# A change to a kernel

A Trainium2 kernel in Tile for eight cores. Each change is traced through the code before it is run; then its result is given, and at the end why.

## The inputs

From the reference program:

~~~python
D_MODEL = 1024
BATCH = 1
SEQ = 512
DEPTH = 2
N_EVEN = (DEPTH + 1) // 2
N_ODD = DEPTH // 2
ROPE_THETA = 10000.0
BLOCK = 128
NORM_EPS = 1e-5
RET_HEADS = 8
RET_DK = D_MODEL // RET_HEADS
RET_DV = D_MODEL // RET_HEADS
RET_QK_WIDTH = RET_HEADS * RET_DK
RET_WIDTH = RET_HEADS * RET_DV
LRU_WIDTH = D_MODEL
LRU_BLOCKS = 8
LRU_BLOCK_DIM = LRU_WIDTH // LRU_BLOCKS
CONV_WIDTH = 4
LRU_C = 8.0
DIFF_HEADS = 8
DIFF_DH = D_MODEL // DIFF_HEADS
DIFF_DV = 2 * DIFF_DH
DIFF_QK_WIDTH = 2 * DIFF_HEADS * DIFF_DH
DIFF_WIDTH = DIFF_HEADS * DIFF_DV
EVEN_IN = 3 * RET_QK_WIDTH + RET_WIDTH + 2 * LRU_WIDTH
EVEN_MIX = RET_WIDTH + LRU_WIDTH
ODD_IN = 2 * DIFF_QK_WIDTH + 2 * DIFF_WIDTH
ODD_MIX = DIFF_WIDTH
DEEPNORM_ALPHA = (2.0 * DEPTH) ** 0.25
DEEPNORM_BETA = (8.0 * DEPTH) ** -0.25
kernel_name = "hybrid_retention_rglru_diffattn_deepnorm"
~~~

The reference program's inputs, by name, type and shape, before any split over the cores:

~~~text
x: bfloat16 [1, 512, 1024]
ev_w_in: bfloat16 [1, 1024, 6144]
ev_conv_w: bfloat16 [1, 4, 1024]
ev_conv_b: bfloat16 [1, 1024]
ev_gate_a_w: bfloat16 [1, 8, 128, 128]
ev_gate_a_b: bfloat16 [1, 1024]
ev_gate_x_w: bfloat16 [1, 8, 128, 128]
ev_gate_x_b: bfloat16 [1, 1024]
ev_lru_lambda: bfloat16 [1, 1024]
ev_ret_gn_g: bfloat16 [1, 1024]
ev_ret_gn_b: bfloat16 [1, 1024]
ev_w_out: bfloat16 [1, 2048, 1024]
ev_ln_g: bfloat16 [1, 1024]
ev_ln_b: bfloat16 [1, 1024]
od_w_in: bfloat16 [1, 1024, 8192]
od_lambda_q1: bfloat16 [1, 128]
od_lambda_k1: bfloat16 [1, 128]
od_lambda_q2: bfloat16 [1, 128]
od_lambda_k2: bfloat16 [1, 128]
od_subln_g: bfloat16 [1, 256]
od_w_out: bfloat16 [1, 2048, 1024]
od_ln_g: bfloat16 [1, 1024]
od_ln_b: bfloat16 [1, 1024]
~~~

## The kernel

This version passes the check below. Lines that stand in the diff are not repeated here, as marked.

~~~python
import math
import ml_dtypes
import numpy as np
import concourse.bass as bass
from concourse import mybir
BF = mybir.dt.bfloat16
F32 = mybir.dt.float32
F16 = mybir.dt.float16
FR = mybir.dt.float32r
I32 = mybir.dt.int32
ALU = mybir.AluOpType
ACT = mybir.ActivationFunctionType
AX = mybir.AxisListType
G8 = [list(range(8))]
ALPHA = 4.0 ** 0.25
LINIT = 0.8 - 0.6 * math.exp(-0.3)
EPS = 1e-5
TINY = 2.0 ** -64
SCALE = 128.0 ** -0.5
MAGIC = float(0x5F3759DF)
C8 = ("core_a", "core_b", "hbm")
def input_shard_spec():
    v = (None, C8)
    return {
        "ev_conv_w": (None, None, C8),
        "ev_conv_b": v,
        "ev_gate_a_w": (None, C8, None, None),
        "ev_gate_a_b": v,
        "ev_gate_x_w": (None, C8, None, None),
        "ev_gate_x_b": v,
        "ev_lru_lambda": v,
        "ev_ret_gn_g": v,
        "ev_ret_gn_b": v,
    }
def _tables():
    s = np.arange(512, dtype=np.float64)
    f = 10000.0 ** (-np.arange(64, dtype=np.float64) / 64)
# ... lines 38 to 44 stand in the diff
    mask = np.where(k <= q, 0.0, -1e30)
    ident = np.eye(128)
    pair = np.where(q % 32 == k % 32, 1.0 / 1024, 0.0)
    hi = np.float32(ml_dtypes.bfloat16(ALPHA))
    lo = np.float32(ml_dtypes.bfloat16(ALPHA - hi))
    asel = np.zeros((128, 2, 2, 32))
    for a in range(2):
        for t in range(32):
            asel[a * 32 + t, a, 0, t] = hi
            asel[a * 32 + t, a, 1, t] = lo
    pack = np.concatenate([ident, mask, perm, pair, asel.reshape(128, 128)], 1).astype(ml_dtypes.bfloat16)
    lg = np.log(1.0 - 2.0 ** (-5.0 - np.arange(8.0)))
    rel = np.arange(512)[None, :] - np.arange(128)[:, None]
    dec = np.where(rel[None] >= 0, np.exp(lg[:, None, None] * np.maximum(rel, 0)[None]), 0.0) * SCALE
    rows = np.zeros((4, 384))
    for j in range(4):
        rows[j, j * 32:(j + 1) * 32] = 1.0
    rows[0, 128:256] = -1.0
    rows[1, 128:256] = 1.0
    rows[0, 256:384] = 1.0
    return pack, trig, dec.astype(np.float16), rows.astype(ml_dtypes.bfloat16)
def kernel(tc, ins, outs):
    nc = tc.nc
    out = outs[0]
    pack_np, trig_np, dec_np, rows_np = _tables()
    pack_d = nc.inline_tensor(pack_np, name="packtab")
    trig_d = nc.inline_tensor(trig_np, name="trigtab")
    dec_d = nc.inline_tensor(dec_np, name="dectab")
    rows_d = nc.inline_tensor(rows_np, name="rowstab")
    pid = nc.sync.partition_id()
    V, S, T, P, SP = nc.vector, nc.scalar, nc.tensor, nc.gpsimd, nc.sync
    with (
        tc.sbuf_pool(name="sb", bufs=1) as sb,
        tc.sbuf_pool(name="wk", bufs=2) as wk,
        tc.psum_pool(name="ps", bufs=2) as ps,
    ):
        def mm(shape=(128, 512), dt=F32):
            return ps.tile(list(shape), dt, name="mm", tag="mm", bufs=2)
        def tp(shape=(128, 512), dt=F32):
            return ps.tile(list(shape), dt, name="tp", tag="tp", bufs=3)
        def sp_(shape=(128, 512), dt=F32):
            return ps.tile(list(shape), dt, name="s", tag="s", bufs=3)
# ... lines 87 to 95 stand in the diff
                         (P, 8, "ev_ret_gn_g"), (P, 9, "ev_ret_gn_b")):
# ... lines 97 to 118 stand in the diff
        for i, nm in enumerate(["ev_ln_g", "ev_ln_b", "od_ln_g", "od_ln_b"]):
            P.dma_start(out=lnr[:, i, :], in_=ins[nm][:, :].rearrange("o (h c) -> (o h) c", h=4))
        lqk = sb.tile([2, 2, 128], BF, name="lqk")
        for i, nm in enumerate(["od_lambda_q1", "od_lambda_q2"]):
            P.dma_start(out=lqk[i:i + 1, 0, :], in_=ins[nm][:, :])
        for i, nm in enumerate(["od_lambda_k1", "od_lambda_k2"]):
            P.dma_start(out=lqk[i:i + 1, 1, :], in_=ins[nm][:, :])
        slr = sb.tile([1, 256], BF, name="slr")
        P.dma_start(out=slr[:], in_=ins["od_subln_g"][:, :])
# ... lines 128 to 162 stand in the diff
        P.tensor_scalar(ah[:, 2, :], ident, ALPHA - hi, None, ALU.mult)
        identh = ah[:, 0, :]
        wz = sb.tile([128, 512], BF, name="wz")
        V.memset(wz[:], 0.0)
        for _ in range(2):
            wp = mm()
            for i in range(4):
                T.matmul(wp[:], lhsT=wz[:, 0:128], rhs=wz[:], start=i == 0, stop=i == 3)
        xT = sb.tile([128, 8, 512], BF, name="xT")
        pc = sb.tile([128, 10], F32, name="pc")
        diag = sb.tile([128, 4, 128], BF, name="diag")
        hp = sb.tile([128, 12], F32, name="hp")
        conv_b, lamc = pc[:, 4:5], pc[:, 7:8]
        def transpose_x(t2):
            for k2 in range(4):
                xp = tp((128, 2, 2, 128), BF)
                for k in range(2):
                    for t in range(2):
                        T.transpose(xp[:, k, t, :], x_sb[:, t2 * 2 + t, (k2 * 2 + k) * 128:(k2 * 2 + k + 1) * 128], ident)
                dst = xT[:, k2 * 2:k2 * 2 + 2, t2 * 256:(t2 + 1) * 256]
                src = xp[:].rearrange("p k t f -> p k (t f)")
                if k2 % 2:
# ... lines 185 to 220 stand in the diff
            S.activation(y, v, ACT.Ln, bias=bias)
            return S.activation(y, y, ACT.Exp, scale=-0.5)
# ... lines 223 to 243 stand in the diff
            T.matmul(gx_ps[:], lhsT=gw[:, 1, :], rhs=xc[:], start=True, stop=True)
            ta = sb.tile([128, 512], F32, name="ta")
# ... lines 246 to 261 stand in the diff
                for t_ in tanhs:
                    after(pre, t_)
# ... lines 264 to 274 stand in the diff
                    S.activation(tz[:, c], tz[:, c], ACT.Ln)
                    S.activation(tz[:, c], tz[:, c], ACT.Exp, scale=0.5)
                (V if a == 0 else P).tensor_tensor(u[:, c], u[:, c], tz[:, c], ALU.mult)
                V.tensor_tensor_scan(hl[:, c], av[:, c], u[:, c], 0.0 if a == 0 else hl[:, 255:256], ALU.mult, ALU.add)
                P.tensor_tensor(mix[a][:, :, 1, :], hl[:, c].rearrange("p (s t) -> p s t", t=32),
                                sgf[:, 1, c].rearrange("p (s t) -> p s t", t=32), ALU.mult)
# ... lines 281 to 294 stand in the diff
            if dve:
                V.tensor_tensor(dst, ra[:], r[:], ALU.add)
            else:
                S.activation(dst, r[:], ACT.Copy, scale=scale)
            yield
        def warm(n):
# ... lines 301 to 317 stand in the diff
            for t in range(2):
                for k in range(8):
                    last = T.matmul(p_[:, t, :], lhsT=xT[:, k, (2 * a + t) * 128:(2 * a + t + 1) * 128], rhs=ew[:, 2, k, :],
                             start=k == 0, stop=k == 7)
            S.copy(vce[:, 2 * a:2 * a + 2, :], p_[:])
            return last
        def retain(a):
            qT = kq[a][:, 1, :]
            st = wk.tile([128, 4, 256], FR, name="st")
            nj = 2 * a + 2
            for j in range(nj):
                n = 128 if j == nj - 1 else 256
                o = 256 - n
                s_ps = sp_()
                T.matmul(s_ps[:, 0:n], lhsT=kq[j // 2][:, 0, (j % 2) * 128:(j % 2 + 1) * 128], rhs=qT[:, o:256], start=True, stop=True)
                d0 = a * 256 + o - j * 128
                i_ = V.tensor_tensor(st[:, j, o:256], s_ps[:, 0:n], dec[:, d0:d0 + n], ALU.mult)
            sts.append(i_)
            yield
            ret = tp((128, 2, 128))
            st6 = wk.tile([128, 2, 6], F32, name="st6")
            mv = wk.tile([128, 2, 2], F32, name="mv")
            for i in range(2):
                for j in range(2 * a + i + 1):
                    T.matmul(ret[:, i, :], lhsT=st[:, j, i * 128:(i + 1) * 128], rhs=vce[:, j, :], start=j == 0, stop=j == 2 * a + i)
            for i in range(2):
                V.bn_stats(st6[:, i, :], ret[:, i, :])
                V.bn_aggr(mv[:, i, :], st6[:, i, :])
            rs = wk.tile([128, 2], F32, name="rs")
            act_rsqrt(rs[:], mv[:, :, 1], epst[:])
            rn = wk.tile([128, 2, 128], F16, name="rn")
            for i in range(2):
                i_ = V.tensor_scalar(rn[:, i, :], ret[:, i, :], mv[:, i, 0:1], rs[:, i:i + 1], ALU.subtract, ALU.mult)
            rns.append(i_)
            yield
            rt = tp((128, 256), F16)
            for i in range(2):
                T.transpose(rt[:, i * 128:(i + 1) * 128], rn[:, i, :], identh)
            rg = wk.tile([128, 256], F32, name="rg")
# ... lines 357 to 369 stand in the diff
            first = None
            for n, (b, r) in enumerate(order):
                if n == 8:
                    yield
                for q in range(4):
                    i_ = T.matmul(z[q * 32:(q + 1) * 32, :], lhsT=m[:, r, b, :], rhs=wo(b, r)[:, q * 256:(q + 1) * 256],
                                  start=False, stop=n == len(order) - 1, tile_position=(0, q * 32))
                    if n == 0 and q == 0:
                        res.append(i_)
        def act_rsqrt2(y, v, scale):
            l_ = S.activation(y, v, ACT.Ln, scale=scale, bias=epst[:])
            e_ = S.activation(y, y, ACT.Exp, scale=-0.5)
            return l_, e_
        def layer_norm(z, gi, dst, res):
            sq = wk.tile([128, 256], BF, name="sq")
            sv = wk.tile([128, 2], F32, name="sv")
            S.activation(sq[:], z[:], ACT.Square, accum_out=sv[:, 1:2])
            V.reduce_sum(sv[:, 0:1], z[:], axis=AX.X)
            yield
            pm = tp((128, 2))
            T.matmul(pm[:], lhsT=pairm[:], rhs=sv[:], start=True, stop=True)
            q4 = wk.tile([128, 4], F32, name="q4")
            V.tensor_copy(q4[:, 0:2], pm[:])
            V.scalar_tensor_tensor(q4[:, 2:3], q4[:, 0:1], q4[:, 0:1], q4[:, 1:2], ALU.mult, ALU.subtract)
            res.extend(act_rsqrt2(q4[:, 3:4], q4[:, 2:3], -1.0))
            zc = wk.tile([128, 256], F32, name="zc")
            V.scalar_tensor_tensor(zc[:], z[:], q4[:, 0:1], lng[:, gi, :], ALU.subtract, ALU.mult)
            V.scalar_tensor_tensor(dst, zc[:], q4[:, 3:4], lng[:, gi + 1, :], ALU.mult, ALU.add)
# ... lines 398 to 414 stand in the diff
            for j in range(2):
                T.transpose(htp[:, j * 4:(j + 1) * 4, :].rearrange("p q t -> p (q t)"), hown[a][:, j * 128:(j + 1) * 128], identh)
            hTo = wk.tile([128, 8, 32], F16, name="hTo")
            S.copy(hTo[:], htp[:])
            with tc.collective(replica_groups=G8, shared_outs=[hT[a][:]], sems=1, stream=a) as cc:
                inc = cc.remote_dma_broadcast_einops(hT[a][:], hTo[:], remote_sem=cc.sems[0], repeat="R p k t -> S p k R t")
                cc.wait_inc(cc.sems[0], inc, acquire=[hT[a][:]])
            yield
        sync = mybir.DependencyClass.Sync
        ln1, ln2 = [], []
        kt = lambda k: (k % 2) * 4 + k // 2
        kTo = sb.tile([128, 2, 512], FR, name="kTo")
        qTo = [sb.tile([128, 2, 256], FR, name=f"qTo{a}") for a in range(2)]
        v2 = sb.tile([128, 4, 256], BF, name="v2")
        gate = sb.tile([128, 4, 256], F32, name="gate")
        mx2 = [sb.tile([128, 8, 2, 32], BF, name=f"mx2{a}") for a in range(2)]
        rmx2 = [sb.tile([128, 8, 2, 32], BF, name=f"rmx2{a}") for a in range(2)]
        def odd_k(a, i, dst):
            p_ = mm((128, 2, 256))
            first = None
            for h in range(2):
                for k in range(8):
                    i_ = T.matmul(p_[:, h, :], lhsT=ow[:, k, i, h * 128:(h + 1) * 128], rhs=hT[a][:, kt(k)].rearrange("p r t -> p (r t)"),
# ... lines 438 to 446 stand in the diff
            for k in range(8):
                if k == 4:
                    yield
                T.matmul(p_[:].rearrange("p a b -> p (a b)"), lhsT=hT[a][:, kt(k), 4 * (t % 2):4 * (t % 2) + 4].rearrange("p r t -> p (r t)"),
                         rhs=ow[:, k, 2:4, :].rearrange("p a b -> p (a b)"), start=k == 0, stop=k == 7)
            th = wk.tile([128, 256], F32, name="th2")
            with tc.issue_after(tset.ins):
                i_ = S.activation(th[:], p_[:, 1, :], ACT.Tanh, scale=0.5)
            S.copy(v2[:, t, :], p_[:, 0, :])
            tanhs.append(i_)
            yield
            V.scalar_tensor_tensor(gate[:, t, :], th[:], 1.0, p_[:, 1, :], ALU.add, ALU.mult)
            P.tensor_tensor(gate[:, t, :], gate[:, t, :], sgr[:], ALU.mult)
            yield
        def soft(t, res):
            n = (t + 1) * 128
            both = []
            if t < 2:
                s_ps = sp_((128, 2, 256))
                sv = [s_ps[:, h, 0:n] for h in range(2)]
            else:
                sv = [sp_()[:, 0:n] for h in range(2)]
            m4 = wk.tile([128, 3, 2], F32, name="m4")
            for h in range(2):
                T.matmul(sv[h], lhsT=qTo[t // 2][:, h, (t % 2) * 128:(t % 2 + 1) * 128], rhs=kTo[:, h, 0:n], start=True, stop=False)
                T.matmul(sv[h][:, t * 128:n], lhsT=ident, rhs=mask, start=False, stop=True)
            if t < 2:
                V.reduce_max(m4[:, 0, :], s_ps[:, :, 0:n], axis=AX.X, negate=True)
            p_ = wk.tile([128, 2, 512], BF, name="p")
            for h in range(2):
                if t >= 2:
                    V.reduce_max(m4[:, 0, h:h + 1], sv[h], axis=AX.X, negate=True)
                S.activation(p_[:, h, 0:n], sv[h], ACT.Exp, bias=m4[:, 0, h:h + 1], accum_out=m4[:, 1, h:h + 1])
            dg = wk.tile([128, 2, 128], BF, name="dg")
            for h in range(2):
                V.reciprocal(m4[:, 2, h:h + 1], m4[:, 1, h:h + 1])
                V.tensor_scalar(dg[:, h, :], ident, m4[:, 2, h:h + 1], None if h == 0 else nlam[:], ALU.mult, *(() if h == 0 else (ALU.mult,)))
            yield
            w_ps = tp()
            for b in range(t + 1):
                for h in range(2):
                    T.matmul(w_ps[:, b * 128:(b + 1) * 128], lhsT=p_[:, h, b * 128:(b + 1) * 128], rhs=dg[:, h, :], start=h == 0, stop=h == 1)
            wT = wk.tile([128, 512], BF, name="wT")
            V.tensor_copy(wT[:, 0:n], w_ps[:, 0:n])
            res.append(wT)
            yield
        def attend(ts, wTs):
            a, m = ts[0] // 2, len(ts)
            o = tp((128, m, 256))
            sq = wk.tile([128, 256], BF, name="sq")
            o4 = wk.tile([128, 4, 2], F32, name="o4")
            for i, t in enumerate(ts):
                for b in range(t + 1):
                    T.matmul(o[:, i, :], lhsT=wTs[i][:, b * 128:(b + 1) * 128], rhs=v2[:, b, :], start=b == 0, stop=b == t)
            for i in range(m):
                S.activation(sq[:], o[:, i, :], ACT.Square, accum_out=o4[:, 0, i:i + 1])
            y = o4[:, 1, 0:m]
            if a == 0:
                vv, t_ = o4[:, 2, 0:m], o4[:, 3, 0:m]
                V.tensor_scalar(vv, o4[:, 0, 0:m], 1.0 / 256, EPS, ALU.mult, ALU.add)
                V.tensor_scalar(y.bitcast(I32), vv.bitcast(I32), -0.5, MAGIC, ALU.mult, ALU.add)
                for _ in range(2):
                    V.tensor_tensor(t_, y, y, ALU.mult)
                    V.scalar_tensor_tensor(t_, t_, -0.5, vv, ALU.mult, ALU.mult)
                    V.scalar_tensor_tensor(y, t_, 1.5, y, ALU.add, ALU.mult)
            else:
                with tc.issue_after(tset2.ins):
                    act_rsqrt2(y, o4[:, 0, 0:m], 1.0 / 256)
            on = wk.tile([128, m, 256], BF, name="on")
            for i, t in enumerate(ts):
                V.scalar_tensor_tensor(on[:, i, :], o[:, i, :], o4[:, 1, i:i + 1], gate[:, t, :], ALU.mult, ALU.mult)
            yield
            for i, t in enumerate(ts):
                ot = tp((128, 2, 4, 32), BF)
                for e in range(2):
                    T.transpose(ot[:, e].rearrange("p s t -> p (s t)"), on[:, i, e * 128:(e + 1) * 128], ident)
                S.copy(mx2[a][:, (t % 2) * 4:(t % 2) * 4 + 4].rearrange("p s e t -> p e s t"), ot[:])
            yield
        ov = out[0].rearrange("(a r t) (q c) -> a q t r c", a=2, t=32, q=4)
        def odd_out(a):
            z = zbank()
            for c in range(2):
                T.matmul(z[:], lhsT=ah[:, 1 + c, :], rhs=hown[a][:], start=c == 0, stop=False)
            yield from out_proj(z, rmx2[a], lambda b, r: wo2[r // 2][:, (r % 2) * 2 + b, :],
                                [(b, r) for r in range(8) for b in range(2)], [])
            oown = wk.tile([128, 256], BF, name="oown")
            with tc.issue_after(tset2.ins):
                yield from layer_norm(z, 2, oown[:], ln2)
            yield
            oall = oboth[:, a]
            with tc.collective(replica_groups=G8, shared_outs=[oall], sems=4, stream=a) as cc:
                inc = [cc.remote_dma_broadcast_einops(oall[h * 32:(h + 1) * 32], oown[h * 32:(h + 1) * 32, :],
                                                      remote_sem=cc.sems[h], repeat="R p f -> S p R f") for h in range(4)]
                for h in range(4):
                    cc.wait_inc(cc.sems[h], inc[h], acquire=[oall[h * 32:(h + 1) * 32]])
# ... lines 542 to 573 stand in the diff
                ls = sb.tile([2, 2], F32, name="ls")
                lsb = sb.tile([2, 128], F32, name="lsb")
                nlam = sb.tile([128, 1], F32, name="nlam")
                sgr = sb.tile([128, 256], F32, name="sgr")
# ... lines 578 to 609 stand in the diff
            next(q0)
            next(q0)
            next(k0)
            tset = S.preload_act_table_set("exp_and_others")
            for l_ in ln1:
                after(tset, l_)
            v = [odd_vg(t) for t in range(4)]
            ws = []
            f = [soft(t, ws) for t in range(4)]
            next(v[0])
            next(q0)
            next(v[0])
            next(v[0])
            next(f[0])
            next(v[1])
            next(v[1])
            next(v[1])
            next(f[1])
            next(k1)
            next(k1)
            next(f[0])
            next(f[1])
            next(q1)
            next(q1)
            next(k1)
            a0 = attend((0, 1), ws)
            next(a0)
            next(v[2])
            next(q1)
            next(v[2])
            next(f[2])
            next(v[3])
# ... lines 642 to 648 stand in the diff
            next(v[2])
            next(f[3])
            next(v[3])
            a1 = [attend((t,), [ws[t]]) for t in (2, 3)]
            next(a1[0])
            next(a1[1])
            g0, g1 = odd_out(0), odd_out(1)
# ... lines 656 to 662 stand in the diff
            warm(3)
            next(g1)
            next(g1)
            next(g1)
            next(g1)
~~~

## The check

Each version is built for the chip and then run in the instruction-level simulator with its race detector on. The run must end, and the outputs must be finite and agree with the reference within bounds. A version can fail by a data race, a semaphore race, a deadlock, NaN or inf, wrong values, a read of memory that it has not written, or a refusal by the build. The simulator fills memory that was never written with NaN and refuses most reads of bytes that still belong to an earlier tile. Tile gives a tile its slot at its first write; tiles of one tag take their slots in the order in which the code first writes them, while other ready work may be reordered; a deadlock over slots is found when the kernel is built.

## Change 1, to the kernel above

~~~diff
--- before.py
+++ after.py
@@ -38,7 +38,7 @@
     ang = f[:, None] * s[None, :]
     cos = np.concatenate([np.cos(ang), np.cos(ang)], 0)
     sin = np.concatenate([np.sin(ang), -np.sin(ang)], 0)
-    trig = np.concatenate([cos, sin], 1).astype(np.float16)
+    trig = np.concatenate([cos[:, :256], sin[:, :256], cos[:, 256:], sin[:, 256:]], 1).astype(np.float16)
     perm = np.zeros((128, 128))
     perm[np.arange(128), (np.arange(128) + 64) % 128] = 1.0
     q, k = np.arange(128)[:, None], np.arange(128)[None, :]
@@ -87,9 +87,7 @@
         x_sb = sb.tile([128, 4, 1024], BF, name="x_sb", tag="big")
         pack = sb.tile([128, 640], BF, name="pack")
         ident, mask = pack[:, 0:128], pack[:, 128:256]
-        S.dma_start(out=pack[:], in_=pack_d[:, :])
-        for t in range(4):
-            (S if t == 2 else SP).dma_start(out=x_sb[:, t, :], in_=ins["x"][0, t * 128:(t + 1) * 128, :])
+        S.dma_start(out=pack[:, 0:128], in_=pack_d[:, 0:128])
         S.preload_act_table_set("natural_log_exp_and_others")
         prow = sb.tile([10, 128], BF, name="prow")
         for e, r, nm in ((S, 7, "ev_lru_lambda"), (P, 4, "ev_conv_b"), (P, 5, "ev_gate_a_b"), (P, 6, "ev_gate_x_b"),
@@ -97,22 +95,32 @@
             e.dma_start(out=prow[r:r + 1, :], in_=ins[nm][:, :])
         S.dma_start(out=prow[0:4, :], in_=ins["ev_conv_w"][0])
         gw = sb.tile([128, 2, 128], BF, name="gw")
-        S.dma_start(out=gw[:, 0, :], in_=ins["ev_gate_a_w"][0, 0])
-        S.dma_start(out=gw[:, 1, :], in_=ins["ev_gate_x_w"][0, 0])
         ew = sb.tile([128, 6, 8, 128], BF, name="ew")
         ewin = ins["ev_w_in"][0].rearrange("(k p) e -> p k e", p=128)
         def load_ew(i):
             SP.dma_start(out=ew[:, i], in_=ewin[:, :, bass.ds(pid * 128 + i * 1024, 128)])
+        trig = sb.tile([128, 2, 2, 256], F16, name="trig")
+        def load_x(t):
+            SP.dma_start(out=x_sb[:, t, :], in_=ins["x"][0, t * 128:(t + 1) * 128, :])
+        def load_trig(a):
+            SP.dma_start(out=trig[:, a], in_=trig_d[:, a * 512:(a + 1) * 512].rearrange("p (c f) -> p c f", c=2))
+        load_x(0)
+        load_x(1)
         load_ew(4)
+        load_x(2)
+        load_x(3)
         load_ew(3)
+        SP.dma_start(out=gw[:, 0, :], in_=ins["ev_gate_a_w"][0, 0])
+        SP.dma_start(out=gw[:, 1, :], in_=ins["ev_gate_x_w"][0, 0])
         load_ew(5)
         load_ew(1)
-        trig = sb.tile([128, 1024], F16, name="trig")
-        SP.dma_start(out=trig[:], in_=trig_d[:, :])
+        load_trig(0)
         load_ew(0)
         load_ew(2)
         dec = sb.tile([128, 512], F16, name="dec")
         SP.dma_start(out=dec[:], in_=dec_d[bass.ds(pid, 1), :, :].rearrange("o p f -> (o p) f"))
+        SP.dma_start(out=pack[:, 128:640], in_=pack_d[:, 128:640])
+        load_trig(1)
         rows = sb.tile([4, 384], BF, name="rows")
         P.dma_start(out=rows[:], in_=rows_d[:, :])
         lnr = sb.tile([4, 4, 256], BF, name="lnr")
@@ -128,35 +136,23 @@
         xown = sb.tile([64, 1024], BF, name="xown")
         for a in range(2):
             SP.dma_start(out=xown[a * 32:(a + 1) * 32, :], in_=ins["x"][0, bass.ds(pid * 32 + a * 256, 32), :])
-        wo1 = [sb.tile([128, 4, 1024], BF, name=f"wo1{j}", tag=f"wo1{j}") for j in range(4)]
-        w1v = ins["ev_w_out"][0].rearrange("(k p) e -> p k e", p=128)
-        for j in (2, 3, 0, 1):
-            for i in range(4):
-                SP.dma_start(out=wo1[j][:, i, :], in_=w1v[:, j * 4 + i, :])
+        wo1 = sb.tile([128, 2, 1024], BF, name="wo1")
+        for b in (1, 0):
+            SP.dma_start(out=wo1[:, b, :], in_=ins["ev_w_out"][0, bass.ds(pid * 128 + b * 1024, 128), :])
         ow = sb.tile([128, 8, 4, 256], BF, name="ow")
-        pre_ow, pre_w2 = {}, {}
+        pre_ow = {}
         owin = ins["od_w_in"][0].rearrange("(k p) e -> p k e", p=128)
         for i in (1, 0, 2, 3):
             for k in (0, 4):
                 pre_ow.setdefault(i, []).append(SP.dma_start(out=ow[:, k:k + 4, i, :], in_=owin[:, k:k + 4, bass.ds(pid * 256 + i * 2048, 256)]))
-        wo2 = [sb.tile([128, 4, 1024], BF, name=f"wo2{j}", tag=f"wo1{j}" if j > 1 else f"wo2{j}") for j in range(4)]
-        w2v = ins["od_w_out"][0].rearrange("(k p) e -> p k e", p=128)
-        for j in range(4):
-            for i in range(4):
-                pre_w2[j, i] = SP.dma_start(out=wo2[j][:, i, :], in_=w2v[:, j * 4 + i, :])
         cr = sb.tile([128, 2, 128], FR, name="cr")
         P.tensor_copy(cr[:, 0, :], ident)
         P.tensor_copy(cr[:, 1, :], pack[:, 256:384])
         identr, permr = cr[:, 0, :], cr[:, 1, :]
         pairm = sb.tile([128, 128], F32, name="pairm")
-        npairm = sb.tile([128, 128], F32, name="npairm")
-        one1 = sb.tile([1, 129], F32, name="one1")
-        P.memset(one1[:, 0:128], 1.0)
-        P.memset(one1[:, 128:129], EPS)
         P.tensor_copy(pairm[:], pack[:, 384:512])
         asel = pack[0:64, 512:640].rearrange("p (a c t) -> p a c t", a=2, c=2)
         ah = sb.tile([128, 3, 128], F16, name="ah")
-        P.tensor_scalar(npairm[:], pack[:, 384:512], -1.0, None, ALU.mult)
         hi = float(np.float16(ALPHA))
         P.tensor_copy(ah[:, 0, :], ident)
         P.tensor_scalar(ah[:, 1, :], ident, hi, None, ALU.mult)
@@ -185,36 +181,24 @@
                     S.copy(dst, src)
                 else:
                     V.tensor_copy(dst, src)
-        transpose_x(0)
-        transpose_x(1)
-        pps = tp((128, 10), BF)
-        T.transpose(pps[:], prow[:], ident[0:10, 0:10])
-        V.tensor_copy(pc[:], pps[:])
-        for k in range(4):
-            V.tensor_scalar(diag[:, k, :], ident, pc[:, k:k + 1], None, ALU.mult)
-        V.scalar_tensor_tensor(hp[:, 0:1], lamc, -1.0, lamc, ALU.mult, ALU.min)
-        S.activation(hp[:, 1:2], hp[:, 0:1], ACT.Exp)
-        sp_ln = S.activation(hp[:, 2:3], hp[:, 1:2], ACT.Ln, bias=1.0)
-        with tc.issue_after(sp_ln.ins):
-            S.preload_act_table_set("exp_and_others")
-        V.tensor_scalar(hp[:, 3:4], lamc, -1.0, 0.0, ALU.mult, ALU.max)
-        V.tensor_tensor(hp[:, 2:3], hp[:, 2:3], hp[:, 3:4], ALU.add)
-        V.tensor_scalar(hp[:, 4:5], hp[:, 2:3], 4.0, None, ALU.mult)
-        V.tensor_scalar(hp[:, 5:6], hp[:, 2:3], -4.0, None, ALU.mult)
-        V.tensor_scalar(hp[:, 6:7], hp[:, 2:3], -8.0, None, ALU.mult)
-        V.tensor_scalar(hp[:, 7:9], pc[:, 5:7], 0.5, None, ALU.mult)
-        V.tensor_scalar(hp[:, 9:11], pc[:, 8:10], 0.5, None, ALU.mult)
-        def rsqrt(*cols):
-            w = [(wk.tile([128, 2], F32, name=f"nt{i}"), y, v) for i, (y, v) in enumerate(cols)]
-            for t, y, v in w:
-                V.tensor_scalar(y.bitcast(I32), v.bitcast(I32), -0.5, MAGIC, ALU.mult, ALU.add)
-            for t, y, v in w:
-                V.tensor_scalar(t[:, 1:2], v, -0.5, None, ALU.mult)
-            for _ in range(2):
-                for t, y, v in w:
-                    V.tensor_scalar(t[:, 0:1], y, y, t[:, 1:2], ALU.mult, ALU.mult)
-                for t, y, v in w:
-                    V.scalar_tensor_tensor(y, t[:, 0:1], 1.5, y, ALU.add, ALU.mult)
+        def small_params():
+          pps = tp((128, 10), BF)
+          T.transpose(pps[:], prow[:], ident[0:10, 0:10])
+          V.tensor_copy(pc[:], pps[:])
+          for k in range(4):
+              V.tensor_scalar(diag[:, k, :], ident, pc[:, k:k + 1], None, ALU.mult)
+          V.scalar_tensor_tensor(hp[:, 0:1], lamc, -1.0, lamc, ALU.mult, ALU.min)
+          S.activation(hp[:, 1:2], hp[:, 0:1], ACT.Exp)
+          sp_ln = S.activation(hp[:, 2:3], hp[:, 1:2], ACT.Ln, bias=1.0)
+          with tc.issue_after(sp_ln.ins):
+              S.preload_act_table_set("exp_and_others")
+          V.tensor_scalar(hp[:, 3:4], lamc, -1.0, 0.0, ALU.mult, ALU.max)
+          V.tensor_tensor(hp[:, 2:3], hp[:, 2:3], hp[:, 3:4], ALU.add)
+          V.tensor_scalar(hp[:, 4:5], hp[:, 2:3], 4.0, None, ALU.mult)
+          V.tensor_scalar(hp[:, 5:6], hp[:, 2:3], -4.0, None, ALU.mult)
+          V.tensor_scalar(hp[:, 6:7], hp[:, 2:3], -8.0, None, ALU.mult)
+          V.tensor_scalar(hp[:, 7:9], pc[:, 5:7], 0.5, None, ALU.mult)
+          V.tensor_scalar(hp[:, 9:11], pc[:, 8:10], 0.5, None, ALU.mult)
         epst = sb.tile([128, 1], F32, name="epst")
         V.memset(epst[:], EPS)
         def act_rsqrt(y, v, bias):
@@ -223,21 +207,32 @@
         def after(later, earlier, cls=mybir.DependencyClass.NoSync):
             tc.add_manual_dep(later.ins, earlier.ins.name, mybir.DependencyInfo(cls, mybir.DependencyReason.DATA), reason="order")
         mix = [sb.tile([128, 8, 2, 32], BF, name=f"mix{a}") for a in range(2)]
-        rmix = [sb.tile([128, 8, 2, 32], BF, name=f"rmix{a}") for a in range(2)]
+        part = [sb.tile([128, 8, 256], BF, name=f"part{a}") for a in range(2)]
+        rpart_ = sb.tile([128, 2, 8, 256], BF, name="rpart", tag="wo23")
+        rpart = [rpart_[:, a] for a in range(2)]
         tanhs, rns, sts = [], [], []
         sgf = sb.tile([128, 2, 512], F32, name="sgf")
-        def lru():
+        xb = sb.tile([128, 515], BF, name="xb")
+        V.memset(xb[:, 0:3], 0.0)
+        def proj_xb(a):
+            p_ = mm((128, 256))
+            for k in range(8):
+                T.matmul(p_[:], lhsT=ew[:, 4, k, :], rhs=xT[:, k, a * 256:a * 256 + 256], start=k == 0, stop=k == 7)
+            V.tensor_copy(xb[:, 3 + a * 256:259 + a * 256], p_[:])
+        def silu(i, w):
             p_ = mm()
             for k in range(8):
-                T.matmul(p_[:], lhsT=ew[:, 4, k, :], rhs=xT[:, k, :], start=k == 0, stop=k == 7)
-            xb = sb.tile([128, 515], BF, name="xb")
-            V.memset(xb[:, 0:3], 0.0)
-            V.tensor_copy(xb[:, 3:515], p_[:])
+                T.matmul(p_[:], lhsT=ew[:, w, k, :], rhs=xT[:, k, :], start=k == 0, stop=k == 7)
+            th = wk.tile([128, 512], F32, name="th", tag="th")
+            tanhs.append(S.activation(th[:], p_[:], ACT.Tanh, scale=0.5))
+            V.scalar_tensor_tensor(sgf[:, i, :], th[:], 1.0, p_[:], ALU.add, ALU.mult)
+        def lru():
             xc_ps = sp_()
             for k in range(4):
                 T.matmul(xc_ps[:], lhsT=diag[:, k, :], rhs=xb[:, k:k + 512], start=k == 0, stop=k == 3)
             xc = sb.tile([128, 512], BF, name="xc")
             S.activation(xc[:], xc_ps[:], ACT.Identity, bias=conv_b)
+            silu(0, 3)
             ga_ps = sp_()
             T.matmul(ga_ps[:], lhsT=gw[:, 0, :], rhs=xc[:], start=True, stop=True)
             gx_ps = sp_()
@@ -246,16 +241,10 @@
             ti = sb.tile([128, 512], BF, name="ti")
             S.activation(ta[:], ga_ps[:], ACT.Tanh, bias=hp[:, 7:8], scale=0.5)
             S.activation(ti[:], gx_ps[:], ACT.Tanh, bias=hp[:, 8:9], scale=0.5)
+            silu(1, 5)
             av = sb.tile([128, 512], F32, name="av")
             a2 = sb.tile([128, 512], F32, name="a2")
             tz = sb.tile([128, 512], F32, name="tz")
-            for i, w in enumerate((3, 5)):
-                p_ = mm()
-                for k in range(8):
-                    T.matmul(p_[:], lhsT=ew[:, w, k, :], rhs=xT[:, k, :], start=k == 0, stop=k == 7)
-                th = wk.tile([128, 512], F32, name="th", tag="th")
-                tanhs.append(S.activation(th[:], p_[:], ACT.Tanh, scale=0.5))
-                V.scalar_tensor_tensor(sgf[:, i, :], th[:], 1.0, p_[:], ALU.add, ALU.mult)
             pre = S.activation(tz[:], ta[:], ACT.Tanh, bias=hp[:, 4:5], scale=hp[:, 4:5])
             with tc.issue_after(pre.ins):
                 pre = S.preload_act_table_set("natural_log_exp_and_others")
@@ -264,11 +253,11 @@
             u = sb.tile([128, 512], F32, name="u")
             V.scalar_tensor_tensor(u[:], ti[:], 1.0, xc[:], ALU.add, ALU.mult)
             hl = sb.tile([128, 512], F32, name="hl")
-            with tc.issue_after(pre.ins):
-                S.activation(a2[:], ta[:], ACT.Exp, bias=hp[:, 6:7], scale=hp[:, 6:7])
-                S.activation(av[:], ta[:], ACT.Exp, bias=hp[:, 5:6], scale=hp[:, 5:6])
             def half(a):
                 c = slice(a * 256, a * 256 + 256)
+                with tc.issue_after(pre.ins):
+                    S.activation(a2[:, c], ta[:, c], ACT.Exp, bias=hp[:, 6:7], scale=hp[:, 6:7])
+                    S.activation(av[:, c], ta[:, c], ACT.Exp, bias=hp[:, 5:6], scale=hp[:, 5:6])
                 V.scalar_tensor_tensor(tz[:, c], a2[:, c], 1.0, tz[:, c], ALU.add, ALU.mult)
                 (V if a == 0 else P).tensor_scalar(tz[:, c], tz[:, c], 0.0625, TINY, ALU.mult, ALU.max)
                 with tc.issue_after(pre.ins):
@@ -281,14 +270,15 @@
             return half
         vce = sb.tile([128, 4, 128], FR, name="vce")
         kq = []
-        def rope(p_, dst, cs, dve, scale=1.0):
-            yield
-            ra = wk.tile([128, 2, 256], FR, name="ra")
-            rb = wk.tile([128, 2, 256], FR, name="rb")
-            V.tensor_tensor(ra[:], p_[:], trig[:, None, cs].broadcast_to([128, 2, 256]), ALU.mult)
-            V.tensor_tensor(rb[:], p_[:], trig[:, None, cs.start + 512:cs.stop + 512].broadcast_to([128, 2, 256]), ALU.mult)
-            yield
-            r = tp((128, 2, 256))
+        def rope(p_, dst, a, dve, scale=1.0):
+            yield
+            n = p_.shape[1]
+            ra = wk.tile([128, n, 256], FR, name="ra", tag=f"ra{n}")
+            rb = wk.tile([128, n, 256], FR, name="rb", tag=f"rb{n}")
+            V.tensor_tensor(ra[:], p_[:], trig[:, None, a, 0, :].broadcast_to([128, n, 256]), ALU.mult)
+            V.tensor_tensor(rb[:], p_[:], trig[:, None, a, 1, :].broadcast_to([128, n, 256]), ALU.mult)
+            yield
+            r = tp((128, n, 256))
             if not dve:
                 T.matmul(r[:], lhsT=identr, rhs=ra[:], start=True, stop=False)
             T.matmul(r[:], lhsT=permr, rhs=rb[:], start=dve, stop=True)
@@ -301,17 +291,13 @@
             d = sp_()
             for i in range(n):
                 T.matmul(d[:], lhsT=wz[:, 0:128], rhs=wz[:], start=i == 0, stop=i == n - 1)
-        def even_kq(a):
-            cs = slice(a * 256, a * 256 + 256)
-            p_ = mm((128, 2, 256))
-            for j, w in enumerate((1, 0)):
-                if j:
-                    yield
-                for k in range(8):
-                    T.matmul(p_[:, j, :], lhsT=ew[:, w, k, :], rhs=xT[:, k, cs], start=k == 0, stop=k == 7)
-            d = sb.tile([128, 2, 256], FR, name=f"kq{a}")
-            kq.append(d)
-            yield from rope(p_, d[:], cs, a == 0)
+        for a in range(2):
+            kq.append(sb.tile([128, 2, 256], FR, name=f"kq{a}"))
+        def even_kq(a, j):
+            p_ = mm((128, 1, 256))
+            for k in range(8):
+                T.matmul(p_[:, 0, :], lhsT=ew[:, (1, 0)[j], k, :], rhs=xT[:, k, a * 256:a * 256 + 256], start=k == 0, stop=k == 7)
+            yield from rope(p_, kq[a][:, j:j + 1, :], a, a == 0)
         def even_v(a):
             cs = slice(a * 256, a * 256 + 256)
             p_ = mm((128, 2, 128))
@@ -357,13 +343,13 @@
             S.activation(rg[:], rt[:], ACT.Identity, scale=hp[:, 9:10], bias=hp[:, 10:11])
             V.tensor_tensor(mix[a][:, :, 0, :], rg[:].rearrange("p (s t) -> p s t", t=32),
                             sgf[:, 0, a * 256:a * 256 + 256].rearrange("p (s t) -> p s t", t=32), ALU.mult)
-            a2a(a, mix[a], rmix[a])
             yield
         def a2a(a, src, dst):
-            with tc.collective(replica_groups=G8, shared_outs=[dst[:]], sems=1, stream=a) as cc:
-                inc = cc.remote_dma_broadcast_einops(dst[:].rearrange("p r b t -> p r (b t)"), src[:].rearrange("p s b t -> p s (b t)"),
-                                                     remote_sem=cc.sems[0], rearrange="R p S f -> S p R f")
-                cc.wait_inc(cc.sems[0], inc, acquire=[dst[:]])
+            with tc.collective(replica_groups=G8, shared_outs=[dst], sems=1, stream=a) as cc:
+                inc = cc.remote_dma_broadcast_einops(dst, src, remote_sem=cc.sems[0], rearrange="R p S f -> S p R f")
+                cc.wait_inc(cc.sems[0], inc, acquire=[dst])
+        def a2a_mix(a):
+            a2a(a, mx2[a][:].rearrange("p s b t -> p s (b t)"), rmx2[a][:].rearrange("p r b t -> p r (b t)"))
         def zbank():
             return ps.tile([128, 256], F32, name="z", tag="mm", bufs=2)
         def out_proj(z, m, wo, order, res):
@@ -398,17 +384,34 @@
         hown = [sb.tile([128, 256], F16, name=f"hown{a}") for a in range(2)]
         hT = [sb.tile([128, 8, 8, 32], F16, name=f"hT{a}") for a in range(2)]
         def even_out(a):
+            zs = [mm((128, 2, 256)) if c < 2 else sp_((128, 2, 256)) for c in range(4)]
+            for b in (1, 0):
+                for r in range(8):
+                    for q in range(4):
+                        T.matmul(zs[r // 2][q * 32:(q + 1) * 32, r % 2, :], lhsT=mix[a][:, r, b, :], rhs=wo1[:, b, q * 256:(q + 1) * 256],
+                                 start=b == 1, stop=b == 0, tile_position=(0, q * 32))
+                if b:
+                    yield
+            for c in range(4):
+                dst, src = part[a][:, 2 * c:2 * c + 2, :], zs[c][:]
+                if c % 2:
+                    S.copy(dst, src)
+                else:
+                    V.tensor_copy(dst, src)
+            a2a(a, part[a][:], rpart[a])
+            yield
             z = zbank()
             for c in range(2):
                 for q in range(4):
                     T.matmul(z[q * 32:(q + 1) * 32, :], lhsT=asel[:, a, c, :], rhs=xown[:, q * 256:(q + 1) * 256],
                              start=c == 0, stop=False, tile_position=(0, q * 32))
-            first = []
-            for _ in out_proj(z, rmix[a], lambda b, r: wo1[b * 2 + r // 4][:, r % 4, :], [(b, r) for b in (1, 0) for r in range(8)], first):
-                pass
+            first = None
+            for r in range(8):
+                i_ = T.matmul(z[:], lhsT=ident, rhs=rpart[a][:, r, :], start=False, stop=r == 7)
+                first = first or i_
             if a == 0:
-                for d in pre_ow[1] + pre_ow[0]:
-                    after(d, first[0], sync)
+                for d in pre_ow[2] + pre_ow[3]:
+                    after(d, first, sync)
             yield from layer_norm(z, 0, hown[a][:], ln1)
             yield
             htp = tp((128, 8, 32), F16)
@@ -438,9 +441,9 @@
                                   start=k == 0, stop=k == 7)
                     first = first or i_
             if i == 1:
-                for d in (pre_ow[2] + pre_ow[3]) if a == 0 else list(pre_w2.values()):
-                    after(d, first, sync)
-            yield from rope(p_, dst, slice(a * 256, a * 256 + 256), a == 0 and i == 1, SCALE if i == 0 else 1.0)
+                if a == 1:
+                    load_w2(first)
+            yield from rope(p_, dst, a, a == 0 and i == 1, SCALE if i == 0 else 1.0)
         def odd_vg(t):
             a = t // 2
             p_ = mm((128, 2, 256))
@@ -542,32 +545,45 @@
             for q in range(4):
                 (SP if q % 2 == 0 or a == 0 else S).dma_start(out=ov[a, q], in_=oall[q * 32:(q + 1) * 32])
             yield
-        half = lru()
+        wo2 = []
+        def load_w2(gate_):
+            wo2.extend(sb.tile([128, 4, 1024], BF, name=f"wo2{j}", tag=f"wo2{j}") for j in range(4))
+            w2v = ins["od_w_out"][0].rearrange("(k p) e -> p k e", p=128)
+            for j in range(4):
+                for i in range(4):
+                    after(SP.dma_start(out=wo2[j][:, i, :], in_=w2v[:, j * 4 + i, :]), gate_, sync)
         with tc.manual_schedule(engines={mybir.EngineType.PE}):
-            p0, p1 = even_kq(0), even_kq(1)
+            kr = [[even_kq(a, j) for j in range(2)] for a in range(2)]
             r0, r1, e0, e1 = retain(0), retain(1), even_out(0), even_out(1)
             k0, q0 = odd_k(0, 1, kTo[:, :, 0:256]), odd_k(0, 0, qTo[0][:])
             k1, q1 = odd_k(1, 1, kTo[:, :, 256:512]), odd_k(1, 0, qTo[1][:])
-            next(p0)
-            next(p0)
+            transpose_x(0)
+            proj_xb(0)
+            small_params()
+            transpose_x(1)
+            proj_xb(1)
+            half = lru()
+            next(kr[0][0])
+            next(kr[0][0])
+            next(kr[0][1])
+            next(kr[0][1])
+            next(kr[0][0])
             even_v(0)
-            next(p0)
-            next(p0)
-            next(p1)
+            next(kr[0][1])
+            next(kr[1][0])
             next(r0)
-            next(p1)
+            next(kr[1][0])
+            next(kr[1][1])
             next(r0)
             half(0)
+            next(kr[1][1])
             even_v(1)
-            warm(5)
-            with tc.issue_after(rns[0].ins):
-                next(p1)
+            next(kr[1][0])
+            next(kr[1][1])
+            next(e0)
             next(r0)
-            warm(3)
-            next(p1)
-            warm(2)
+            next(e0)
             next(r1)
-            warm(2)
             with tc.issue_after(sts[1].ins):
                 half(1)
                 lp = sb.tile([2, 128], F32, name="lp")
@@ -578,32 +594,26 @@
                 lng = sb.tile([128, 4, 256], BF, name="lng")
                 P.tensor_copy(lsb[:], rows[0:2, 128:256])
                 P.tensor_tensor(lp[:], lqk[:, 0, :], lqk[:, 1, :], ALU.mult)
-                if True:
-                    for i in range(2):
-                        lg_ps = tp((128, 2, 256))
-                        T.matmul(lg_ps[:], lhsT=rows[:, 0:128], rhs=lnr[:, 2 * i:2 * i + 2, :], start=True, stop=True)
-                        S.copy(lng[:, 2 * i:2 * i + 2, :], lg_ps[:])
-                    sps = tp((128, 256))
-                    T.matmul(sps[:], lhsT=rows[0:1, 256:384], rhs=slr[:], start=True, stop=True)
-                    V.tensor_scalar(sgr[:], sps[:], 0.5 * (1.0 - LINIT), None, ALU.mult)
+                for i in range(2):
+                    lg_ps = tp((128, 2, 256))
+                    T.matmul(lg_ps[:], lhsT=rows[:, 0:128], rhs=lnr[:, 2 * i:2 * i + 2, :], start=True, stop=True)
+                    S.copy(lng[:, 2 * i:2 * i + 2, :], lg_ps[:])
+                sps = tp((128, 256))
+                T.matmul(sps[:], lhsT=rows[0:1, 256:384], rhs=slr[:], start=True, stop=True)
+                V.tensor_scalar(sgr[:], sps[:], 0.5 * (1.0 - LINIT), None, ALU.mult)
                 V.reduce_sum(ls[:, 0:1], lp[:], axis=AX.X)
                 S.activation(ls[:, 1:2], ls[:, 0:1], ACT.Exp)
-                if True:
-                    lps = tp((128, 2))
-                    T.matmul(lps[:, 0:1], lhsT=lsb[:], rhs=ls[:, 1:2], start=True, stop=True)
-                V.tensor_scalar(nlam[:], lps[:, 0:1], -LINIT, None, ALU.add)
-                oboth = sb.tile([128, 2, 8, 256], BF, name="oboth", tag="big")
-            next(e0)
+            next(r1)
             next(r1)
             next(e0)
-            warm(4)
-            next(r1)
-            warm(3)
+            next(e1)
+            next(e1)
             next(e0)
-            warm(4)
             next(e1)
-            warm(3)
-            next(e1)
+            lps = tp((128, 2))
+            T.matmul(lps[:, 0:1], lhsT=lsb[:], rhs=ls[:, 1:2], start=True, stop=True)
+            V.tensor_scalar(nlam[:], lps[:, 0:1], -LINIT, None, ALU.add)
+            oboth = sb.tile([128, 2, 8, 256], BF, name="oboth", tag="big")
             next(k0)
             next(k0)
             next(e1)
@@ -642,7 +652,7 @@
             next(f[3])
             next(a0)
             next(v[3])
-            a2a(0, mx2[0], rmx2[0])
+            a2a_mix(0)
             with tc.issue_after(tanhs[-1].ins):
                 tset2 = S.preload_act_table_set("natural_log_exp_and_others")
             next(f[2])
@@ -656,7 +666,7 @@
             next(g0)
             next(a1[0])
             next(a1[1])
-            a2a(1, mx2[1], rmx2[1])
+            a2a_mix(1)
             next(g0)
             next(g0)
             next(g0)
~~~

### Trace

1. Hunks in order.
- Tables: `trig` columns are regrouped by half.
- Loads: `pack` splits into columns 0:128 and 128:640. `x`, `gw` and `trig` move to SP. `trig` becomes [128,2,2,256].
- Weights: `wo1` shrinks to [128,2,1024]. `wo2` moves into `load_w2`. `npairm` and `one1` go.
- `small_params` becomes a function, and the `rsqrt` helper goes.
- `part` and `rpart` replace `rmix`. `rpart_` has tag "wo23".
- `proj_xb` and `silu` are split from `lru`. The Exp calls move into `half`.
- `rope` takes `a` and a variable `n`. `even_kq` takes one of k or q.
- `a2a` takes access patterns, and `a2a_mix` is new.
- `even_out` computes partial products in four PSUM tiles, exchanges them and sums them.
- `odd_k` gates `load_w2`.
- The PE schedule is rewritten.

2. Does the regrouped `trig` keep its values? `load_trig(a)` takes columns a*512 to a*512+512, viewed as c=2 by f=256. For a=0 that is cos[:, :256], sin[:, :256]; for a=1 it is the second halves. `trig[:, None, a, 0, :]` is cos and `trig[:, None, a, 1, :]` is sin, as before.

3. Are the halves of `pack` written before use? `ident` uses columns 0:128, loaded on S. `cr`, `pairm` and `asel` use 256:640, loaded by the later SP copy, which is traced before them. The regions are disjoint, and Tile adds the waits.

4. Is anything removed still used? The printed users of rsqrt are `act_rsqrt` and `act_rsqrt2`. `npairm` and `one1` have no printed reader left. `pre_w2` is replaced by the `load_w2` gate.

5. Can `rpart_` and `wo2[3]` share tag "wo23"? `rpart_` is 2*8*256*2 = 8192 bytes and `wo2[3]` is 4*1024*2 = 8192 bytes. `load_w2` is called in the first step of `k1`, after the printed reads of `rpart`. The DMA into the slot waits for those reads, which themselves follow the arrival of all peers' data.

6. Now `lru`. The `xb` halves are written at columns 3:259 and 259:515, and the first three are zeroed, so the conv reads all 515 written columns. `silu` uses the mm tag with two slots; each `p_` is read by Tanh and by V before reuse, and neither depends on later PE work. `half(0)` and `half(1)` write `a2` and `av` for their own columns before reading them.

7. `even_kq`: for j=0 weight slot 1 and for j=1 weight slot 0, giving k in kq[a][:,0] and q in [:,1], as `retain` reads. Each generator yields three times and is advanced three times. At most two `p_` hold mm slots: kr00 and kr01 have both finished their reads in the second step, before `even_v(0)` needs one. That closes.

8. PSUM accumulation in `even_out`. `zs[c]` is (128,2,256) F32, 2048 bytes, one bank. The b=1 pass runs for r=0 with `start=b == 1` on columns 0:256, then r=1 with start on columns 256:512 of the same bank and the same quadrants. The Trainium skill (PSUM page) says that a starting matmul clears the written-bits of the whole bank in the quadrants it writes. After r=1 the bits of r=0's columns are clear.

9. Then the b=0 pass for r=0 has start=False and finds clear bits, so it overwrites. The LRU contribution of b=1 is lost for r=0, 2, 4, 6, while odd r keep theirs. That gives wrong values in every block with even r, if the run reaches its end.

10. Are the steps of `even_out` counted right? Yields: one at `if b: yield`, one after `a2a`, one inside `layer_norm` (after `V.reduce_sum`, before `pm = tp((128, 2))`), one after `yield from layer_norm`, one at the end. That is five. The new schedule advances `e0` twice before `next(r1)` and then, after the second block, runs r1, r1, e0, e1, e1, e0, e1, and later k0, k0, e1.

11. So `e0` is advanced four times in all, and `e1` four times. The fourth step ends at the yield before `htp`. The fifth part, which holds the broadcast into `hT[a]`, is never traced. `odd_k` then reads `hT[a][:, kt(k)]`, which no printed line writes.

12. Does the schedule also fit the mm slots? The mm tag has two slots, shared by `mm()` and `zbank()`. Step e0#3 writes `z` into one slot, once the copies have freed e0's `zs[0]` and `zs[1]`. It stops after the Square and `reduce_sum`. The remaining readers of `z` are `V.scalar_tensor_tensor(zc[:], z[:], q4[:, 0:1], ...)`, in e0#4.

13. That reader needs `q4`, copied from `pm`, and `T.matmul(pm[:], lhsT=pairm[:], ...)` is in e0#4. Between them on PE stand e1#1 and e1#2. In e1#1, r=0 writes `zs[0]` (the other mm slot), and r=2 first-writes `zs[1]`, a third mm tile. It needs the slot of e0's `z`.

14. Can PE run the `pm` matmul first? `with tc.manual_schedule(engines={mybir.EngineType.PE})` holds PE to the written order, so no. The r=2 matmul waits for `z` to be released; `z` is released after `zc`; `zc` waits for `pm`; `pm` stands behind the r=2 matmul. This is a closed cycle with no other exit, since the bufs are two. The tp and s tags do not enter it: `zs[2]` and `zs[3]` use s, with three slots.

15. Step 11 and this cycle compete. The PE order meets the slot cycle before `k0`, whose matmuls read the unwritten `hT`. A slot deadlock is found during the build, while unwritten bytes show in the simulator; whether the builder objects earlier to a tile with no writer is not shown by the printed lines.

16. Weighing: three faults stand. The slot cycle on mm is certain for the printed order and is met at build time. The unwritten `hT` is second, and the lost partial sums of steps 8 and 9 would show only in a finished run. The forecast is a deadlock over the mm slots.

Verdict before the run: it deadlocks (chance of passing: 3 in 100).

### Result

The version deadlocked.

~~~text
concourse.bass_interp.DeadlockException: Deadlock detected!
Tile mm_658 (needed by I-669, InstMatmult from kernel.py::391) is waiting for a slot of tag 'mm' (without tag= or offset=, a tile's tag is its name) of pool 'ps' (bufs=2); all of that tag's slots are held by mm_657, z_636.
If the tiles on a line above must be live at the same time, raise bufs= for their tag or give some of them another tag.
Core 0, ins I-670, InstMatmult from kernel.py::391 deadlocked waiting for instruction I-669, InstMatmult from kernel.py::391 to start in instruction I-670
Core 0, ins I-671, InstMatmult from kernel.py::391 deadlocked waiting for instruction I-669, InstMatmult from kernel.py::391 to start in instruction I-671
Core 0, ins I-673, InstMatmult from kernel.py::391 deadlocked waiting for instruction I-670, InstMatmult from kernels/tile_own_0
~~~

## Trying a fix

Steps 12 to 14 found it: `z_636` is the `z` of `e0`, `mm_657` and `mm_658` are `zs[0]` and `zs[1]` of `e1`, and I-669 is the stuck matmul. The patch also mends steps 8, 9 and 11. The message's end is cut.

~~~diff
--- before.py
+++ after.py
@@ -390,5 +390,5 @@
                     for q in range(4):
                         T.matmul(zs[r // 2][q * 32:(q + 1) * 32, r % 2, :], lhsT=mix[a][:, r, b, :], rhs=wo1[:, b, q * 256:(q + 1) * 256],
-                                 start=b == 1, stop=b == 0, tile_position=(0, q * 32))
+                                 start=b == 1 and r % 2 == 0, stop=b == 0, tile_position=(0, q * 32))
                 if b:
                     yield
@@ -606,8 +606,10 @@
             next(r1)
             next(r1)
-            next(e0)
             next(e1)
             next(e1)
             next(e0)
+            next(e0)
+            next(e0)
+            next(e1)
             next(e1)
             lps = tp((128, 2))
~~~

The partial products of `e1` now leave both mm slots before `z` of `e0` takes one, and `e0` frees it before `k0` needs it. Each generator gets five steps, so both `hT` tiles are written. One start per bank and quadrant keeps every partial sum. What remains at risk is a left-out dependence, bf16 rounding of the exchanged partials, or a fault in the collectives that the deadlock hid. Chance of passing: 77 in 100.

The patched version stopped with an error in the simulator.

~~~text
concourse.bass_interp.WorkerFailure: Worker process crashed during simulation: 1 (exit code 1), 2 (exit code 1), 3 (exit code 1), 4 (exit code 1), 5 (exit code 1), 6 (exit code 1), 7 (exit code 1), 8 (exit code 1)
Worker 1 raised RuntimeError: I-532: start=False matmul into mm_486 outside an open accumulation group in that PSUM bank (none started, already stopped, or the data belongs to another group): missing start=True?
(The other workers' errors are in this exception's `raised`, and on stderr.)
~~~

### A second try, on top of the first

The slot deadlock is gone; the first try fell short in the new start rule, whose stop it left as it was. The message refuses I-532, a start=False matmul into `mm_486`. Recounted, `mm_486` is very likely `zs[0]` of `e0`, and I-532 the first b=0 matmul of r=1. With one start per bank and quadrant, r=0 and r=1 share one group. `stop=b == 0` closes it at r=0 of the b=0 pass, so r=1 comes to a stopped group. Every odd r has the same fault. The change's `stop=b == 0` suited one group per r, which its bank-wide start could not keep. The repair needs one stop, on the last matmul of each bank and quadrant: b=0, odd r. A second start would clear bits still needed.

~~~diff
--- before.py
+++ after.py
@@ -390,5 +390,5 @@
                     for q in range(4):
                         T.matmul(zs[r // 2][q * 32:(q + 1) * 32, r % 2, :], lhsT=mix[a][:, r, b, :], rhs=wo1[:, b, q * 256:(q + 1) * 256],
-                                 start=b == 1 and r % 2 == 0, stop=b == 0, tile_position=(0, q * 32))
+                                 start=b == 1 and r % 2 == 0, stop=b == 0 and r % 2 == 1, tile_position=(0, q * 32))
                 if b:
                     yield
~~~

Each bank and quadrant now sees four matmuls: start at even r, two in the middle, stop at odd r in the b=0 pass. The copies come after all stops. `out_proj` stops its four quadrants one by one and passed before, so quadrants should not close each other. The main risk left is `z`, where four quadrant starts are followed by matmuls over all 128 partitions, and whatever the simulator had not yet reached. Chance of passing: 80 in 100.

The patched version passed the check.

The run confirms the patch for the check; the patched version was not run on a chip. It cures the fault. With the moved advances, the partial products of `e1` no longer stand on PE between the two normalisation steps of `e0`. The change's exchange of partial sums stays. The first try's build shows the slot cycle gone. No run tested the start rule or the fifth advances alone, so neither is proven singly. The printed lines show no other place to mend.

## Why change 1 failed

The rule comes from the code and the first message: three live tiles of a tag with two slots deadlock where PE, held to the written order by `manual_schedule`, can reach the release of either held tile only past the matmul that waits for a slot. Before the change `even_out` held one tile of 'mm', its `z`, so even those of `e0` and `e1` at once would have fitted the two slots. Moving two advances of `e1` ahead of `z` removes the cycle.

The second message gives the simulator's rule for the groups here: a matmul of this kernel with `start=False` needs an open group in its bank, per quadrant. One start per bank and quadrant therefore goes with one stop, on its last matmul. Of the two, the start is what guards the sums: the Trainium skill (PSUM page) says that a start clears the written-bits of the whole bank in the quadrants written, while the stop flag has no observable effect on hardware. The second try's edit of `stop` therefore only satisfies the simulator's rule and would change no value on a chip; the slot cycle, the lost sums and the missing broadcast were mended by the first try. The old lines had one group per quadrant of `z`, with one start and one stop.

On a chip. The build stops while the instructions are being ordered, so no program exists and nothing reaches a chip.

The trace in hindsight. The forecast was right, by the right cause; steps 12 to 14 decided it. Two details of steps 1 and 4 are false, and neither bears on the forecast. Step 1 says that `x` and `trig` move to SP, but `trig` was already loaded there and of `x` only the t=2 part moves from S. Step 4 names `act_rsqrt` and `act_rsqrt2` as users of `rsqrt`, but neither calls the removed helper, and no printed line does.

The result settles step 15's doubt: the slot cycle was raised before any complaint about `hT`. Steps 8 and 9 (cleared written-bits) and 10 and 11 (four advances where five are needed) recount correctly but were not run to an outcome. Step 16 says that the lost sums would show only in a finished run; by the rule in the second message the simulator would very likely have refused, at the latest, the `start=False` matmul of r=1, since `stop=b == 0` had closed the group at r=0. No step asks what the stop flags do to a group shared by two values of r; the first try's run showed that. The patched version starts and stops each bank once per quadrant and advances `e0` and `e1` five times each.

To carry over. When a hand-ordered PE schedule interleaves generators that share a PSUM tag, count the live tiles at each advance, and check that the matmul leading to the last read of a held tile is not written after the matmul that needs its slot. Where several sums are open at once in a bank and quadrant, start on the first matmul there and stop on the last.
